# A change to a kernel

A Trainium2 kernel in raw Bass. Each change is traced through the code before it is run; then its result is given, and at the end why.

## The inputs

From the reference program:

~~~python
D_MODEL = 1024
BATCH = 1
SEQ = 256
DEPTH = 1
MIX_WIDTH = D_MODEL
MOBA_HEAD_DIM = 64
MOBA_WIDTH = MIX_WIDTH // 2
MOBA_HEADS = MOBA_WIDTH // MOBA_HEAD_DIM
MOBA_BLOCK = 256
MOBA_TOPK = 3
MOBA_Q_CHUNK = 64
GDN_HEAD_DIM = 128
GDN_WIDTH = MIX_WIDTH - MOBA_WIDTH
GDN_HEADS = GDN_WIDTH // GDN_HEAD_DIM
GDN_CONV = 4
GDN_CHUNK = 64
N_GROUPS = 4
EXPERTS_PER_GROUP = 8
EXPERT_TOPK = 2
EXPERT_FF = D_MODEL // 4
RMS_EPS = 1e-6
IN_SPLITS = (MOBA_WIDTH, MOBA_WIDTH, MOBA_WIDTH, 3 * GDN_WIDTH, GDN_WIDTH, GDN_HEADS, GDN_HEADS)
IN_PROJ_WIDTH = 3 * MOBA_WIDTH + 4 * GDN_WIDTH + 2 * GDN_HEADS
GRID_W = 64
CTX_LEN = 256
HEAD_DIM = 64
A_HEADS = 8
A_KV_HEADS = 2
A_WINDOW = 128
A_BLOCK = 128
B_HEADS = 8
NA_MAX_KH = 8
NA_KW = 16
NA_ROW_BLOCK = 2
A_WIDTH = A_HEADS * HEAD_DIM
A_KV_WIDTH = A_KV_HEADS * HEAD_DIM
B_WIDTH = B_HEADS * HEAD_DIM
MIX_WIDTH_2 = A_WIDTH + B_WIDTH
IN_COLS = A_WIDTH + 2 * A_KV_WIDTH + 3 * B_WIDTH
N_MOD = 6
ROPE_BASE = 10000.0
EPS = 1e-6
def setup_inputs(seed=0):
    out = dict(first_inputs(seed))
    for name, value in second_inputs(seed + 1).items():
        if name != "x":
            out[name + "_2"] = value
    return out
def setup_inputs(seed=0):
    import zlib
    import numpy as np
    out = dict(_drawn_inputs(seed))
    spreads = {}
    factors = {'gdn_norm': 3.549,
     'final_norm': 2.919,
     'b_mod_2': 3.455,
     'norm1_g_2': 6.725,
     'qn_a_2': 8.0,
     'kn_a_2': 8.0,
     'sink_a_2': 8.0,
     'qn_b_2': 8.0,
     'kn_b_2': 8.0,
     'rpb_b_2': 25.646,
     'on_a_2': 13.955,
     'on_b_2': 19.901,
     'norm2_g_2': 3.933}
    for name, (base, spread) in spreads.items():
        noise = np.random.default_rng([zlib.crc32(name.encode()), seed]).standard_normal(out[name].shape)
        drawn = base * np.exp(spread * noise) if base else spread * noise
        out[name] = __import__('jax').numpy.asarray(drawn.astype(out[name].dtype))
    for name, factor in factors.items():
        out[name] = (out[name] * factor).astype(out[name].dtype)
    return out
~~~

## The kernel

This version passes the check below. Parts that the changes do not touch are left out, as marked.

~~~python
from contextlib import ExitStack
import concourse.bass as bass
import numpy as np
from concourse import mybir
F32 = mybir.dt.float32
F32R = mybir.dt.float32r
I32 = mybir.dt.int32
ALU = mybir.AluOpType
ACT = mybir.ActivationFunctionType
AX = mybir.AxisListType.X
P = 128
T = 256
NB = T // P
D = 1024
KD = D // P
# ... lines 16 to 19 left out
GH, GD = 4, 128
# ... lines 21 to 26 left out
EPG = P // SLOTS
ROUNDS = T // SLOTS
PASSES = NE // EPG
GRID = 64
AH, BH, HD = 8, 8, 64
# ... lines 32 to 35 left out
SLOT = 2048
NS = 8
MU = 12
LEVELS = 7
OUTPUTS_AT, SINK_AT, DIVIDE_AT, SQUARES_AT, NORM_AT = 19, 20, 22, 24, 26
MOD_LEVELS, MOD_DELTA, MOD_MIXED = (0, 1, 2, 3, 4, 5, 6), (7, 8, 9), (10, 11)
def constants():
    cols, at = [], {}
# ... lines 44 to 46 left out
        at[name] = (sum(c.shape[1] for c in cols), a.shape[1])
# ... lines 48 to 86 left out
ROWS = {}
# ... lines 88 to 90 left out
    ROWS[_name] = _n
    _n += _k
N_ROWS = _n
def two_blocks(nc, consts, where, i, out):
    with ExitStack() as ctx:
        def sb(name, shape, dt=F32):
            return ctx.enter_context(nc.sbuf_tensor(name, shape, dt))
        def sem(name):
            return ctx.enter_context(nc.semaphore(name))
        C = sb("consts", [P, consts.shape[1]])
# ... lines 101 to 106 stand in the diff
        with ExitStack() as place:
            for name, first, shape in (("hidden_parts", 2048, [P, 2, 2, 512]), ("unit_parts0", 8192, [P, 2, SLOT]),
                                       ("unit_parts1", 13824, [P, 2, SLOT]), ("column_parts", 17920, [P, 2, KD, T]),
                                       ("unit_parts2", 22016, [P, 2, SLOT])):
                if first > end:
# ... lines 112 to 117 stand in the diff
        vc = sb("vec_cols", [P, N_ROWS])
        modT = sb("mod_cols", [P, 48, 2])
        modA = sb("mod_gains", [P, 3, KD])
        wr = sb("w_route", [P, KD, NR])
        qkn = sb("qk_gains", [P, 4, HD])
        head4 = sb("per_head4", [P, 2, 4])
        sink = sb("sinks", [P, AH])
        brow = sb("bmod_rows", [6 * KD, P])
        bcol = sb("bmod_cols", [P, 6 * KD])
        col = sb("small", [P, 512])
        def ar(a, *dims):
            n = int(np.prod(dims))
            v = arena[:, a:a + n]
            if len(dims) == 1:
# ... lines 132 to 138 stand in the diff
        g = ar(8192, GQKV, T)
        convin = ar(11264, GQKV, T + 3)
        bv, DU, PT = ar(11264, NB, GH, P), ar(12288, NB, GH, P), ar(13312, NB, GH, P)
        sq = ar(14372, 8, T)
        X, Y = ar(14372, NB, GH, P), ar(15396, NB, GH, P)
# ... lines 144 to 149 left out
        csil = ar(25380, KD, 32)
        rows = ar(25636, P)
# ... lines 152 to 177 left out
        bias = (ar(6144, BH, T), ar(2048, BH, T))
# ... lines 179 to 182 left out
        PSV = [ctx.enter_context(nc.psum_tensor(f"psv{n}", [P, 512], F32)) for n in range(3)]
        PSA = [ctx.enter_context(nc.psum_tensor(f"psa{n}", [P, 512], F32)) for n in range(3)]
        PSX = [ctx.enter_context(nc.psum_tensor(f"psx{n}", [P, 512], F32)) for n in range(2)]
# ... lines 186 to 191 stand in the diff
        s_pad0, s_pad1, s_pad2, s_bias_rows, bias_done = map(sem, ("s_pad0", "s_pad1", "s_pad2", "s_bias_rows", "bias_done"))
        v_ready, v_free, a_ready, a_free = map(sem, ("v_ready", "v_free", "a_ready", "a_free"))
        mod_ready, mod_copied = sem("mod_ready"), sem("mod_copied")
        power_req, power_done, dve_chain, act_chain = map(sem, ("power_req", "power_done", "dve_chain", "act_chain"))
        moe_unit_used, moe_onehots_picked = sem("moe_unit_used"), sem("moe_onehots_picked")
        unit_landed = [sem(f"unit_landed{n}") for n in range(NS)]
        expert_landed = [sem(f"expert_landed{n}") for n in range(MU)]
        unit2_landed = [sem(f"unit2_landed{n}") for n in range(NS)]
        squares_done, rows_normed, pad_done, silu_done, conv_done, qk_squares_done, qk_normed = map(
            sem, ("squares_done", "rows_normed", "pad_done", "silu_done", "conv_done", "qk_squares_done", "qk_normed"))
# ... lines 202 to 208 stand in the diff
            sem, ("route_exp_req", "route_exp_done", "chosen_done", "trips_ready"))
        moe_onehots_done, moe_tokens_ready, moe_tokens_copied, moe_scatter_ready, moe_scatter_copied, moe_gate_up_done, moe_silu_done, moe_hidden_done, moe_hidden_turned, moe_hidden_copied, moe_down_done, moe_down_copied, moe_sums_ready, moe_sums_added = map(
            sem, ("moe_onehots_done", "moe_tokens_ready", "moe_tokens_copied", "moe_scatter_ready", "moe_scatter_copied", "moe_gate_up_done", "moe_silu_done", "moe_hidden_done", "moe_hidden_turned", "moe_hidden_copied", "moe_down_done",
                  "moe_down_copied", "moe_sums_ready", "moe_sums_added"))
        scores2_done, exps2_done, turned2_done, probs2_copied, heads_squared = map(sem, ("scores2_done", "exps2_done", "turned2_done", "probs2_copied", "heads_squared"))
        upper_done, lower_done, columns_split = map(sem, ("upper_done", "lower_done", "columns_split"))
        qk2_normed, max2_done, sink_req, sink_exp_done, values2_done, values2_copied, heads_divided = map(
            sem, ("qk2_normed", "max2_done", "sink_req", "sink_exp_done", "values2_done", "values2_copied", "heads_divided"))
        mlp_gate_summed, mlp_up_summed = sem("mlp_gate_summed"), sem("mlp_up_summed")
        mlp_bank_ready, mlp_down_done, mlp_gate_done, mlp_hidden_done, mlp_sum_done, result_done, dbg = map(
            sem, ("mlp_bank_ready", "mlp_down_done", "mlp_gate_done", "mlp_hidden_done", "mlp_sum_done", "result_done", "dbg"))
# ... lines 220 to 222 left out
        gab = col[:, 8:24].rearrange("p (b n) -> p b n", b=NB)
        beta = col[:, 24:32].rearrange("p (b n) -> p b n", b=NB)
        gl = col[:, 32:40].rearrange("p (b n) -> p b n", b=NB)
# ... lines 226 to 230 left out
        gt = col[:, 76:100].rearrange("p (n b k) -> p n b k", n=3, b=NB)
        alog = col[:, 100:104]
# ... lines 233 to 245 left out
        def slot_of(n):
            return ring[:, n % NS, :]
        pre = []
        def unit512(lst, w, c0, ncols=512):
            kk = SLOT // ncols
            for k0 in range(0, KD, kk):
                lst.append((ncols, w[k0 * P:(k0 + kk) * P, c0:c0 + ncols].rearrange("(k p) n -> p k n", p=P)))
# ... lines 253 to 263 stand in the diff
            unit512(pre, w_out, n * 512)
        for n in MOD_MIXED:
            unit512(pre, w_mod, n * 512)
        w_in2 = i["w_in_2"].rearrange("l d n -> (l d) n")
        unit512(pre, w_in2, 512, 256)
# ... lines 269 to 281 left out
        def load_expert_unit(sp, n, e0):
            v = mview(n).rearrange("p (e n) -> p e n", e=EPG)
            if n < KD:
                up_half, pair = divmod(n, 4)
                src = (w_gate, w_up)[up_half][bass.ds(e0, EPG), :, :].rearrange("e (p k) f -> p e (k f)", k=KD)
                sp.dma_start(v, src[:, :, pair * 2 * FF:(pair + 1) * 2 * FF]).then_inc(expert_landed[n], 32)
            else:
                half, fc = divmod(n - KD, 2)
                src = w_down[bass.ds(e0, EPG), fc * P:(fc + 1) * P, half * 512:half * 512 + 512]
# ... lines 291 to 298 left out
        for c0 in (0, 1280, 768, 1792):
# ... lines 300 to 314 left out
        SB, TB = (PSA[0], PSA[1], PSA[2], PSV[2]), (PSV[0], PSV[1])
# ... lines 316 to 328 left out
        at = {}
        freed, freed2 = [], []
        @block.tensor
        def _(pe):
            def split_product(o, l, r, first, last):
                pe.matmul(o, l[0], r[0], start=first, stop=False)
                pe.matmul(o, l[1], r[0], start=False, stop=False)
                return pe.matmul(o, l[0], r[1], start=False, stop=last)
            nv = na = nu = 0
            def v_bank():
                nonlocal nv
                nv += 1
                if nv > 3:
                    pe.wait_ge(v_free, nv - 3)
                return PSV[(nv - 1) % 3]
            def a_bank():
                nonlocal na
                na += 1
                if na > 3:
                    pe.wait_ge(a_free, na - 3)
                return PSA[(na - 1) % 3]
            def unit(k=1):
                nonlocal nu
                got = []
                for _ in range(k):
                    pe.wait_ge(unit_landed[nu % NS], 16 * (nu // NS + 1))
                    ncols, src = pre[nu]
                    got.append(slot_view(nu, ncols, src))
                    nu += 1
                return got
            ident = c("ident")
# ... lines 360 to 379 left out
            pe.transpose(bank[:, 0:KD], rows[0:KD, :], ident[0:KD, 0:KD]).then_inc(v_ready, 1)
            keep_busy(6)
            pe.wait_ge(rows_normed, 1)
            turn(hn)
            pe.wait_ge(v_free, nv)
            pe.wait_ge(a_free, na)
            def cols_T(units):
                for pair in range(2):
                    bank = a_bank()
                    for cc in range(2):
                        for k in range(KD):
                            w = units[k // 4][:, k % 4, (2 * pair + cc) * P:(2 * pair + cc + 1) * P]
                            mm = pe.matmul(bank[:, cc * T:(cc + 1) * T], w, hT[:, k, :],
# ... lines 393 to 408 stand in the diff
                units = unit(2)
                bank = mod_bank(n)
                before = [m for m in range(n) if mod_bank(m) is bank]
                if before:
                    pe.wait_ge(mod_copied, before[-1] + 1)
                for r in range(2):
                    for j in range(4):
                        k = 4 * r + j
                        mm = pe.matmul(bank[32 * j:32 * j + 32, :], csil[:, k, :], units[r][:, j, :],
                                       start=(r == 0), stop=(r == 1))
                mm.then_inc(mod_ready, 1)
                freed.extend([(mod_ready, n + 1)] * 2)
            def mod_sums(n):
# ... lines 422 to 426 left out
                mm.then_inc(v_ready, 1)
                if n in (4, 5, 10, 11):
                    bank = v_bank()
                    pe.matmul(bank[:], c("sumrow"), mod_part(n), start=True, stop=True).then_inc(v_ready, 1)
                at["mod", n] = nv
            def mod_tiles(tiles):
                for m, n in enumerate(tiles):
                    mod_products(n)
# ... lines 435 to 457 stand in the diff
                mm = pe.matmul(bank[:, 4 * b:4 * b + 4], c("upto"), gl[:, b, :], start=True, stop=True)
            mm.then_inc(v_ready, 1)
            pe.wait_ge(decay_rows_done, 1)
            for b in range(NB):
# ... lines 462 to 471 stand in the diff
                bank = v_bank()
                for h in range(GH):
                    mm = pe.transpose(bank[:, h * P:(h + 1) * P], g[:, 8 + h, b * P:(b + 1) * P], ident)
                mm.then_inc(v_ready, 1)
# ... lines 476 to 478 left out
            mm.then_inc(v_ready, 1)
            for b in range(NB):
# ... lines 481 to 484 left out
                mm.then_inc(v_ready, 1)
                at["BT"] = nv
                bank = v_bank()
                for h in range(GH):
# ... lines 489 to 512 stand in the diff
                            mm = pe.matmul(bank[:, h * P:(h + 1) * P], Y[:, b, h, :], Wm[:, b, h, :],
                                           start=True, stop=True)
                        mm.then_inc(a_ready, 1)
                    bank = a_bank()
# ... lines 517 to 519 left out
                    mm.then_inc(a_ready, 1)
            def moba_scores(h):
                if h == 0:
                    pe.wait_ge(a_free, qk_at)
# ... lines 524 to 538 left out
            def moba_values(h, p_at):
                pe.wait_ge(v_free, p_at)
                q0 = MD * (h % 2)
                if h > 0 and h % 2 == 0:
                    pe.wait_ge(moba_values_copied, h // 2)
# ... lines 544 to 548 left out
                mm.then_inc(moba_values_done, 1)
            prev_p = None
            for n in range(LEVELS + 1):
                if n < LEVELS:
                    level_w(n)
                    w_at = nv
                moba_scores(n)
# ... lines 556 to 562 stand in the diff
                    mod_sums(MOD_LEVELS[n])
            moba_values(MH - 1, prev_p)
            pe.wait_ge(a_free, na)
            bank = v_bank()
            for h in range(GH):
                mm = pe.matmul(bank[:, h * P:(h + 1) * P], Y[:, 0, h, :], bv[:, 0, h, :], start=True, stop=True)
            mm.then_inc(v_ready, 1)
# ... lines 570 to 575 left out
            mm.then_inc(v_ready, 1)
# ... lines 577 to 750 left out
            def unit2(n):
                pe.wait_ge(unit2_landed[n % NS], 16 * (n // NS + 1))
                ncols, src = post[n]
# ... lines 754 to 797 left out
            def scores2(p):
                steps = []
                for n in (2 * p, 2 * p + 1):
# ... lines 801 to 804 left out
                    if kind == 0:
                        r0, ch, kch, qT, kT, kcT = HD * (h // 4), h % 4, 0, qaT, kaT, kcaT
                        plain, masked = (0, P) if b == 0 else (P, 0)
# ... lines 808 to 906 left out
            def hidden(w, bank, fc, t_0, t_1):
                for k in range(KD):
                    hi, lo = (w_[:, k, fc * P:(fc + 1) * P] for w_ in w)
# ... lines 910 to 959 left out
        def _(sp):
            for b in range(NB):
                sp.dma_start(xres[:, b, :], i["x"][0, b * P:(b + 1) * P, :]).then_inc(s_x[b], 16)
            v = lambda name: i[name]
            def stream(first, end):
                for n in range(first, end):
# ... lines 966 to 971 stand in the diff
                              ("norm2", v("norm2_g_2").rearrange("l (c p) -> (l c) p", p=P)),
                              ("on_a", v("on_a_2").rearrange("l (c p) -> (l c) p", p=P)),
                              ("on_b", v("on_b_2").rearrange("l (c p) -> (l c) p", p=P)),
                              ("conv", v("conv_w").rearrange("l i (c p) -> (l i c) p", p=P)),
# ... lines 976 to 980 left out
                sp.dma_start(rows[r0:r0 + src.shape[0], :], src).then_inc(s_gain if name == "attn" else s_rows, 16)
                if name == "attn":
                    stream(0, 2)
            sp.dma_start(brow[:], v("b_mod_2").rearrange("l (n c) -> (l n) c", c=P)).then_inc(s_rows, 16)
            stream(2, 4)
            sp.dma_start(C[:, FIRST:], i["consts"][:, FIRST:]).then_inc(s_const, 16)
            sp.dma_start(head4[:, 0, :], v("A_log").broadcast_to((P, 4))).then_inc(s_small, 16)
# ... lines 988 to 991 left out
            for which in range(2):
                c0 = (2 + 3 * which) * D
# ... lines 994 to 1035 left out
        def _(act):
            na = 0
            nch = 0
            def link(ins):
                nonlocal nch
                nch += 1
                ins.then_inc(act_chain, 1)
                act.wait_ge(act_chain, nch)
# ... lines 1044 to 1053 left out
            def turned(dst, scale=None, shift=None, pairs=(1, 3)):
                for kp in pairs:
                    bank = a_take()
                    for kk in range(2):
# ... lines 1058 to 1063 left out
                        else:
                            ins = act.activation(dst[:, k, :], b_, ACT.Identity, scale=scale[:, k:k + 1],
                                                 bias=shift[:, k:k + 1])
                    ins.then_inc(a_free, 1)
            for b in range(NB):
                act.wait_ge(s_x[b], 16)
# ... lines 1070 to 1080 stand in the diff
                act.activation(convin[:, 2 * n:2 * n + 2, 3:], bank[:].rearrange("p (c t) -> p c t", c=2),
                               ACT.Copy).then_inc(a_free, 1)
            def conv_silu(n):
                act.wait_ge(conv_done, n + 1)
                act.activation(g[:, 4 * n:4 * n + 4, :], g[:, 4 * n:4 * n + 4, :], ACT.Silu).then_inc(silu_done, 1)
            def conv_squares(n):
                act.wait_ge(silu_done, n + 1)
                act.activation(sq[:, 4 * n:4 * n + 4, :], g[:, 4 * n:4 * n + 4, :], ACT.Square).then_inc(qk_squares_done, 1)
            def moba_inputs(n):
# ... lines 1090 to 1116 stand in the diff
                    act.wait_ge(v_ready, at["mod", n - 2])
                act.activation(mod_part(n), mod_bank(n)[:], ACT.Copy).then_inc(mod_copied, 1)
            act.wait_ge(log_decay_done, 2)
            act.activation(gam[:], Gc[:], ACT.Exp).then_inc(decay_exp_done, 1)
            act.wait_ge(decay_arg_done, 1)
# ... lines 1122 to 1134 stand in the diff
            def moba_exp(h):
                act.wait_ge(moba_max_done, h + 1)
                if h >= 2:
                    act.wait_ge(v_ready, at["E", h - 2])
                for b in range(NB):
                    s0, n = b * P, (b + 1) * P
                    ins = act.activation(mE[:, h % 2, s0:s0 + n], mS[:, h % 2, s0:s0 + n], ACT.Exp,
                                         bias=mmax[:, 2 * (h % 2) + b:2 * (h % 2) + b + 1],
                                         accum_out=msum[:, 2 * (h % 2) + b:2 * (h % 2) + b + 1])
                ins.then_inc(moba_exp_done, 1)
            def x_moba(pair):
                act.wait_ge(moba_values_done, 2 * pair + 2)
                act.activation(mixT[:, pair, :], PSX[0][:, 0:T], ACT.Copy).then_inc(moba_values_copied, 1)
# ... lines 1148 to 1211 left out
            for b in range(NB):
                for r2 in range(2):
                    src = bass.AP(tensor=rpb_pad.tensor, offset=(7 - 2 * b - r2) * GRID,
# ... lines 1215 to 1262 left out
            def upper(q):
                kind, n = mlp[q]
                u_ = at["mlp"] + 3 * n + kind
# ... lines 1266 to 1292 left out
        def _(dve):
            nv = nch = nrs = nsq = 0
            vec = nc.vector
            def link(ins):
                nonlocal nch
                nch += 1
                ins.then_inc(dve_chain, 1)
                dve.wait_ge(dve_chain, nch)
# ... lines 1301 to 1328 left out
            def normed(src, dst):
# ... lines 1330 to 1335 left out
                ins.then_inc(rows_normed, 1)
            def heads(v, n=GH):
                return v.rearrange("p (h j) -> p h j", h=n)
            def spread(v, n):
                return v.unsqueeze(2).broadcast_to((P, v.shape[1], n))
            bank = v_take()
            vec.tensor_copy(vc[:, 0:KD], bank[:, 0:KD]).then_inc(v_free, 1)
# ... lines 1343 to 1348 stand in the diff
                for cc in range(4 * n, 4 * n + 4):
                    w = [vc[:, ROWS["conv"] + r * GQKV + cc:ROWS["conv"] + r * GQKV + cc + 1] for r in range(TAPS)]
                    link(vec.tensor_scalar(g[:, cc, :], convin[:, cc, 0:T], w[0], None, ALU.mult))
                    for r in range(1, TAPS):
                        ins = vec.scalar_tensor_tensor(g[:, cc, :], convin[:, cc, r:r + T], w[r], g[:, cc, :],
                                                       ALU.mult, ALU.add)
                        if r < TAPS - 1 or cc < 4 * n + 3:
                            link(ins)
                ins.then_inc(conv_done, 1)
            bank = v_take()
            vec.tensor_copy(vc[:, KD:], bank[:, KD:N_ROWS])
# ... lines 1360 to 1366 stand in the diff
            vec.tensor_copy(gab[:, 1, :], bank[:, 0:8]).then_inc(v_free, 1)
            dve.wait_ge(v_free, nv)
            dve.wait_ge(s_small, 16 * 7)
            dtb = head4[:, 1, :].unsqueeze(1).broadcast_to((P, NB, 4))
# ... lines 1371 to 1377 stand in the diff
            def qk_norm1(n):
                dve.wait_ge(a_free, at["sums"] - 2 + 2 * n)
                dve.wait_ge(silu_done, n + 1)
                link(vec.reciprocal(sq[:, 4 * n:4 * n + 4, :], sq[:, 4 * n:4 * n + 4, :]))
# ... lines 1382 to 1392 stand in the diff
                for h in range(GH):
                    ins = vec.tensor_scalar(grows[:, b, h * P:(h + 1) * P], c("upto"), gl[:, b, h:h + 1], None, ALU.mult)
            ins.then_inc(decay_rows_done, 1)
# ... lines 1396 to 1402 stand in the diff
            vec.tensor_scalar(nbeta[:], beta[:], -1.0, None, ALU.mult).then_inc(log_decay_done, 1)
            def mod_cols(n):
                bank = v_take()
                vec.tensor_tensor(modT[:, 4 * n:4 * n + 4, :], bank[:, 0:8].rearrange("p (k r) -> p k r", k=4),
                                  bcol[:, 4 * n:4 * n + 4].unsqueeze(2).broadcast_to((P, 4, 2)),
                                  ALU.add).then_inc(v_free, 1)
                if n in (4, 5, 10, 11):
# ... lines 1410 to 1413 left out
                    vec.tensor_tensor(gv, gv, bank[:], ALU.add).then_inc(v_free, 1)
            for b in range(NB):
                bank = v_take()
                if b == 0:
                    dve.wait_ge(log_decay_done, 2)
# ... lines 1419 to 1421 left out
                for h in range(GH):
                    ins = vec.scalar_tensor_tensor(DU[:, b, h, :], bank[:, h * P:(h + 1) * P], Gc[:, b, h:h + 1],
                                                   c("future"), ALU.subtract, ALU.subtract)
                ins.then_inc(v_free, 1)
            dve.wait_ge(decay_exp_done, 1)
            vec.scalar_tensor_tensor(bgam, beta[:, 1, :], -1.0, gam[:, 1, :], ALU.mult, ALU.mult).then_inc(decay_arg_done, 1)
            for b in range(NB):
                bank = v_take()
                vec.tensor_tensor(bv[:, b], heads(bank[:]), spread(beta[:, b, :], P), ALU.mult).then_inc(v_free, 1)
            bank = v_take()
            dve.wait_ge(decay_exp_done, 2)
            vec.tensor_tensor(kdec[:], heads(bank[:]), spread(kd, P), ALU.mult).then_inc(v_free, 1)
            dve.wait_ge(decay_done, 1)
            for b in range(NB):
                bank = v_take()
# ... lines 1437 to 1447 stand in the diff
                bank = v_take()
                if h >= 2:
                    dve.wait_ge(moba_exp_done, h - 1)
                vec.scalar_tensor_tensor(mS[:, h % 2, :], bank[:, 0:384], MD ** -0.5, c("causal"),
                                         ALU.mult, ALU.add).then_inc(v_free, 1)
# ... lines 1453 to 1466 left out
            def moba_turned(h):
                bank = v_take()
                if h >= 2:
                    dve.wait_ge(moba_values_done, h - 1)
# ... lines 1471 to 1477 stand in the diff
                if n < LEVELS:
                    mod_cols(MOD_LEVELS[n])
            bank = v_take()
# ... lines 1481 to 1514 left out
            for hp in range(2):
                bank = v_take()
                vec.tensor_scalar(mixT[:, 4 + 2 * hp:6 + 2 * hp, :], bank[:].rearrange("p (h t) -> p h t", h=2),
                                  vc[:, ROWS["gdn"]:ROWS["gdn"] + 1], None, ALU.mult).then_inc(v_free, 1)
            nsq += 2
            dve.wait_ge(squares_done, nsq)
            rsqrt(ss5[:, 0:2], rs5[:, 0:2], D)
            for b in range(NB):
                ins = vec.tensor_scalar(hnc[:, b, :], hnc[:, b, :], rs5[:, b:b + 1], None, ALU.mult)
            ins.then_inc(rows_normed, 1)
# ... lines 1525 to 1530 stand in the diff
                    for kp in (2 * half, 2 * half + 1):
                        bank = v_take()
                        vec.tensor_copy(xT[:, 2 * kp:2 * kp + 2, :],
# ... lines 1534 to 1659 left out
            for n in range(2):
# ... lines 1661 to 1663 left out
                for w_ in range(2):
                    def part(v_, w__):
# ... lines 1666 to 1751 left out
            for n in range(NT + 4):
                if n < NT:
# ... lines 1754 to 1756 left out
                    src = SB[n % 4][:]
# ... lines 1758 to 1796 left out
            def lower(q):
                dve.wait_ge(upper_done, q + 1)
                kind, n = mlp[q]
                hi, lo = (unit_parts[q % 3][:, m, :] for m in range(2))
                vec.tensor_tensor(lo, slot_of(NPRE + at["mlp"] + 3 * n + kind), hi, ALU.subtract).then_inc(lower_done, 1)
            def split_columns(b):
                dve.wait_ge(v_free, nv)
                dve.wait_ge(a_free, at["h", b])
                hi, lo = (col_parts[:, m, :, b * P:(b + 1) * P] for m in range(2))
# ... lines 1806 to 1824 left out
            for n in range(FP):
# ... lines 1826 to 1839 left out
                hi, lo = hid_parts[:, n % 2, 0, :], hid_parts[:, n % 2, 1, :]
# ... lines 1841 to 1855 left out
        def _(pool):
            nrs = 0
            pl = nc.gpsimd
            def power(dst):
# ... lines 1860 to 1862 left out
                pl.tensor_tensor(dst, dst, c("neghalf")[:, 0:dst.shape[1]], ALU.pow).then_inc(power_done, 1)
            pl.memset(csil[:], 0.0).then_inc(csil_ready, 1)
            pl.memset(convin[:, :, 0:TAPS - 1], 0.0).then_inc(pad_done, 1)
            pl.memset(padr[0:BH, :], 0.0).then_inc(s_pad0, 1)
# ... lines 1867 to 1869 left out
            pool.dma_start(padr[0:BH, 48:48 + 15 * 64].rearrange("h (r c) -> h r c", c=64)[:, :, 0:31],
                           i["rpb_b_2"].rearrange("l h r c -> (l h) r c")).then_inc(s_pad1, 16)
# ... lines 1872 to 1881 stand in the diff
                if n >= 2:
                    pool.wait_ge(v_ready, at["W", n - 2])
                mask = c(f"level{n}").unsqueeze(1).broadcast_to((P, NB * GH, P))
                pl.tensor_tensor(BTm[:, n % 2].rearrange("p b (h j) -> p (b h) j", h=GH),
                                 BT.rearrange("p b (h j) -> p (b h) j", h=GH), mask, ALU.mult).then_inc(level_masked, 1)
# ... lines 1887 to 1891 left out
            for b in range(NB):
                mask = c("columns")[:, b * T:(b + 1) * T].unsqueeze(1).broadcast_to((P, BH, T))
                pl.tensor_tensor(bias[b], bias[b], mask, ALU.add).then_inc(bias_done, 1)
# ... lines 1895 to 1918 left out
~~~

## The check

Each version is built for the chip and then run in the instruction-level simulator with its race detector on. The run must end, and the outputs must be finite and agree with the reference within bounds. A version can fail by a data race, a semaphore race, a deadlock, NaN or inf, wrong values, a read of memory that it has not written, or a refusal by the build. The simulator fills memory that was never written with NaN and refuses most reads of bytes that still belong to an earlier tile.

## Change 1, to the kernel above

~~~diff
--- before.py
+++ after.py
@@ -101,6 +101,9 @@
         def c(name):
             a, n = where[name]
             return C[:, a:a + n]
+        with ExitStack() as place:
+            ring_parts = place.enter_context(nc.sbuf_tensor("ring_parts", [P, NS, SLOT], F32R))
+            row_lo = place.enter_context(nc.sbuf_tensor("row_lo", [P, KD, T], F32R))
         ring = sb("ring", [P, NS, SLOT])
         xres = sb("residual", [P, NB, D])
         parts, end = {}, 0
@@ -112,6 +115,16 @@
                     place.enter_context(nc.sbuf_tensor(f"before_{name}", [P, first - end], F32))
                 parts[name] = place.enter_context(nc.sbuf_tensor(name, shape, F32R))
                 end = first + int(np.prod(shape[1:]))
+        first, end = {}, 0
+        with ExitStack() as place:
+            for name, at_, shape in (("first_upper0", 0, [P, SLOT]), ("row_hi", 2048, [P, KD, T]),
+                                     ("first_upper2", 20004, [P, SLOT]), ("first_upper1", 22308, [P, SLOT])):
+                if at_ > end:
+                    place.enter_context(nc.sbuf_tensor(f"before_{name}", [P, at_ - end], F32))
+                first[name] = place.enter_context(nc.sbuf_tensor(name, shape, F32R))
+                end = at_ + int(np.prod(shape[1:]))
+        row_hi = first["row_hi"]
+        first_upper = [first[f"first_upper{n}"] for n in range(3)]
         hid_parts, col_parts = parts["hidden_parts"], parts["column_parts"]
         unit_parts = [parts[f"unit_parts{n}"] for n in range(3)]
         arena = sb("arena", [P, 28836])
@@ -132,7 +145,7 @@
                 return v
             names = "abcd"[:len(dims)]
             return v.rearrange(f"p ({' '.join(names)}) -> p {' '.join(names)}", **dict(zip(names[1:], dims[1:])))
-        hn, hT = ar(0, NB, D), ar(2048, KD, T)
+        hn, hT = ar(0, NB, D), ar(20004, KD, T)
         Wm, u = ar(0, NB, GH, P), ar(1024, NB, GH, P)
         BTm = ar(17956, 2, NB, 512)
         qk, v_nat, z = ar(4096, 8, T), ar(6144, NB, 512), ar(7168, NB, 512)
@@ -186,6 +199,8 @@
         rpb_pad = nc.dram_tensor("rpb_pad", (BH, 1024), F32, kind="Internal").ap()
         out_sum_ready, out_sum_added = sem("out_sum_ready"), sem("out_sum_added")
         gained, route_gained, logits_ready, logits_taken = map(sem, ("gained", "route_gained", "logits_ready", "logits_taken"))
+        first_upper_done, first_lower_done, first_rows_used, row_hi_done, row_split = map(
+            sem, ("first_upper_done", "first_lower_done", "first_rows_used", "row_hi_done", "row_split"))
         s_ident, s_const, s_gain, s_gate, s_rows, s_small, s_wr = map(sem, ("s_ident", "s_const", "s_gain", "s_gate", "s_rows", "s_small", "s_wr"))
         s_x = [sem(f"s_x{b}") for b in range(NB)]
         s_ctx, s_fin_bc, s_ffn_bc, s_out = map(sem, ("s_ctx", "s_fin_bc", "s_ffn_bc", "s_out"))
@@ -202,7 +217,7 @@
         log_decay_done, decay_rows_done, decay_exp_done, decay_arg_done, decay_done, csil_ready, csil_done, softplus_req, softplus_done = map(
             sem, ("log_decay_done", "decay_rows_done", "decay_exp_done", "decay_arg_done", "decay_done", "csil_ready", "csil_done", "softplus_req",
                   "softplus_done"))
-        inverse_started, level_masked, moba_values_done, moba_values_copied = map(sem, ("inverse_started", "level_masked", "moba_values_done", "moba_values_copied"))
+        level_masked, moba_values_done, moba_values_copied = map(sem, ("level_masked", "moba_values_done", "moba_values_copied"))
         moba_max_done, moba_exp_done, moba_probs_done, delta_out_done, first_block_done, attention_added = map(
             sem, ("moba_max_done", "moba_exp_done", "moba_probs_done", "delta_out_done", "first_block_done", "attention_added"))
         route_exp_req, route_exp_done, chosen_done, trips_ready = map(
@@ -253,11 +268,15 @@
         w_in = i["w_in"].rearrange("l d n -> (l d) n")
         w_mod = i["w_mod_2"].rearrange("l d n -> (l d) n")
         w_out = i["w_out"].rearrange("l d n -> (l d) n")
-        for c0 in (1536, 2048, 2560):
-            unit512(pre, w_in, c0)
+        unit512(pre, w_in, 1536)
         pre.append((8, w_in[:, 3584:3592].rearrange("(k p) n -> p k n", p=P)))
-        for c0 in (1024, 0, 512, 3072):
-            unit512(pre, w_in, c0)
+        FIRST_SPLIT = len(pre)
+        for c0 in (2048, 2304, 2560, 2816):
+            unit512(pre, w_in, c0, 256)
+        unit512(pre, w_in, 1024)
+        for c0 in (0, 256, 512, 768):
+            unit512(pre, w_in, c0, 256)
+        unit512(pre, w_in, 3072)
         for n in range(MOD_MIXED[0]):
             unit512(pre, w_mod, n * 512)
         for n in range(2):
@@ -393,16 +412,49 @@
                                            start=(k == 0), stop=(k == KD - 1))
                     mm.then_inc(a_ready, 1)
                 freed.extend([(a_ready, na)] * 2)
-            def rows_nat(units, take, ready, ncols=512, blocks=range(NB)):
-                for b in blocks:
+            def rows_nat(units, take, ready, ncols=512):
+                for b in range(NB):
                     bank = take()
                     for k in range(KD):
                         per = KD // len(units)
                         mm = pe.matmul(bank[:, 0:ncols], hT[:, k, b * P:(b + 1) * P], units[k // per][:, k % per, :],
                                        start=(k == 0), stop=(k == KD - 1))
                     mm.then_inc(ready, 1)
-                if b == NB - 1:
-                    freed.extend([(ready, nv if ready is v_ready else na)] * len(units))
+                freed.extend([(ready, nv if ready is v_ready else na)] * len(units))
+            def split_unit():
+                nonlocal nu
+                pe.wait_ge(first_lower_done, nu - FIRST_SPLIT + 1)
+                ncols, src = pre[nu]
+                parts_ = (first_upper[(nu - FIRST_SPLIT) % 3][:], ring_parts[:, nu % NS, :])
+                nu += 1
+                return [v.rearrange("p (k n) -> p k n", n=ncols) for v in parts_]
+            def split_cols():
+                hi, lo = split_unit()
+                bank = a_bank()
+                for cc in range(2):
+                    for k in range(KD):
+                        mm = split_product(bank[:, cc * T:(cc + 1) * T], [w[:, k, cc * P:(cc + 1) * P] for w in (hi, lo)],
+                                           [r[:, k, :] for r in (row_hi, row_lo)], k == 0, k == KD - 1)
+                mm.then_inc(a_ready, 1)
+                freed.append((a_ready, na))
+            rows_used = 0
+            def split_rows(take, ready):
+                nonlocal rows_used
+                banks = [take(), take()]
+                for part in range(2):
+                    hi, lo = split_unit()
+                    for b in range(NB):
+                        for kk in range(4):
+                            k = 4 * part + kk
+                            mm = split_product(banks[b][:], [r[:, k, b * P:(b + 1) * P] for r in (row_hi, row_lo)],
+                                               [w[:, kk, :] for w in (hi, lo)], k == 0, k == KD - 1)
+                        if part == 1:
+                            mm.then_inc(ready, 1)
+                    if part == 0:
+                        mm.then_inc(first_rows_used, 1)
+                        rows_used += 1
+                        freed.append((first_rows_used, rows_used))
+                freed.append((ready, nv if ready is v_ready else na))
             def mod_products(n):
                 if n == 0:
                     pe.wait_ge(csil_done, 1)
@@ -435,23 +487,24 @@
                     if m > 0:
                         mod_sums(n - 1)
                 mod_sums(tiles[-1])
-            for n in range(3):
-                cols_T(unit(2))
-                if n == 0:
-                    pe.wait_ge(s_rows, 16 * len(ROWS))
-                    bank = v_bank()
-                    pe.transpose(bank[:, 0:N_ROWS], rows[0:N_ROWS, :], ident[0:N_ROWS, 0:N_ROWS])
-                    pe.transpose(bank[:, N_ROWS:N_ROWS + 6 * KD], brow[:],
-                                 ident[0:6 * KD, 0:6 * KD]).then_inc(v_ready, 1)
+            cols_T(unit(2))
+            pe.wait_ge(s_rows, 16 * len(ROWS))
+            bank = v_bank()
+            pe.transpose(bank[:, 0:N_ROWS], rows[0:N_ROWS, :], ident[0:N_ROWS, 0:N_ROWS])
+            pe.transpose(bank[:, N_ROWS:N_ROWS + 6 * KD], brow[:], ident[0:6 * KD, 0:6 * KD]).then_inc(v_ready, 1)
             rows_nat(unit(1), v_bank, v_ready, 8)
+            pe.wait_ge(row_split, 1)
+            for _ in range(4):
+                split_cols()
             pe.wait_ge(s_const, 16)
             for n in range(4):
                 pe.wait_ge(qk_squares_done, n // 2 + 1)
                 bank = a_bank()
                 pe.matmul(bank[:], c("ones"), sq[:, 2 * n:2 * n + 2, :], start=True, stop=True).then_inc(a_ready, 1)
             at["sums"] = na
-            rows_nat(unit(2), v_bank, v_ready)
-            cols_T(unit(2))
+            split_rows(v_bank, v_ready)
+            split_cols()
+            split_cols()
             pe.wait_ge(log_decay_done, 1)
             bank = v_bank()
             for b in range(NB):
@@ -462,10 +515,11 @@
                 bank = v_bank()
                 pe.matmul(bank[:], c("ones"), grows[:, b, :],
                           start=True, stop=True).then_inc(v_ready, 1)
-            cols_T(unit(2))
+            split_cols()
+            split_cols()
             qk_at = na
-            z_units = unit(2)
-            rows_nat(z_units, a_bank, a_ready, blocks=(0,))
+            split_rows(a_bank, a_ready)
+            at["z"] = na
             pe.wait_ge(silu_done, 3)
             pe.wait_ge(qk_normed, 2)
             for b in range(NB):
@@ -489,24 +543,30 @@
                     mm = pe.matmul(bank[:, h * P:(h + 1) * P], g[:, 4 + h, b * P:(b + 1) * P],
                                    g[:, h, b * P:(b + 1) * P], start=True, stop=True)
                 mm.then_inc(v_ready, 1)
-            rows_nat(z_units, a_bank, a_ready, blocks=(1,))
-            at["z"] = na
+            mod_products(MOD_LEVELS[0])
             def level_w(n):
                 pe.wait_ge(level_masked, n + 1)
-                if n == 0:
-                    pe.wait_ge(inverse_started, 2)
-                else:
+                if n > 0:
                     pe.wait_ge(a_free, na)
                 for b in range(NB):
                     bank = v_bank()
                     for h in range(GH):
-                        mm = pe.matmul(bank[:, h * P:(h + 1) * P], BTm[:, n % 2, b, h * P:(h + 1) * P], X[:, b, h, :],
-                                       start=True, stop=True)
+                        masked = BTm[:, n % 2, b, h * P:(h + 1) * P]
+                        if n == 0:
+                            mm = pe.transpose(bank[:, h * P:(h + 1) * P], masked, ident)
+                        else:
+                            mm = pe.matmul(bank[:, h * P:(h + 1) * P], masked, X[:, b, h, :], start=True, stop=True)
                     mm.then_inc(v_ready, 1)
                 at["W", n] = nv
             def level_xy(n, w_at):
                 pe.wait_ge(v_free, w_at)
                 for b in range(NB):
+                    if n == 0:
+                        bank = a_bank()
+                        for h in range(GH):
+                            mm = pe.transpose(bank[:, h * P:(h + 1) * P], X[:, b, h, :], ident)
+                        mm.then_inc(a_ready, 1)
+                        continue
                     if n < LEVELS - 1:
                         bank = a_bank()
                         for h in range(GH):
@@ -556,7 +616,8 @@
                 if n > 0:
                     moba_values(n - 1, prev_p)
                 if n < LEVELS:
-                    mod_products(MOD_LEVELS[n])
+                    if n > 0:
+                        mod_products(MOD_LEVELS[n])
                     level_xy(n, w_at)
                 prev_p = moba_turn(n)
                 if n < LEVELS:
@@ -966,6 +1027,9 @@
                     ncols, src = pre[n]
                     if n >= NS:
                         sp.wait_ge(*freed[n - NS])
+                    if n == FIRST_SPLIT + 12 + NS:
+                        for b in range(NB):
+                            sp.dma_start(xres[:, b, :], i["x"][0, b * P:(b + 1) * P, :]).then_inc(s_x[b], 16)
                     sp.dma_start(slot_view(n, ncols, src), src).then_inc(unit_landed[n % NS], 16)
             for name, src in (("attn", v("attn_norm").rearrange("l (c p) -> (l c) p", p=P)),
                               ("norm1", v("norm1_g_2").rearrange("l (c p) -> (l c) p", p=P)),
@@ -1070,11 +1134,19 @@
                 act.activation(hn[:, b, :], xres[:, b, :], ACT.Square, accum_out=ss[:, b:b + 1]).then_inc(squares_done, 1)
             act.wait_ge(v_free, 1)
             turned(hT, vc[:, ROWS["attn"]:ROWS["attn"] + KD])
-            act.wait_ge(s_const, 16)
-            act.wait_ge(csil_ready, 1)
-            act.wait_ge(v_free, 4)
-            act.activation(csil[:, :, 0], vc[:, ROWS["c"]:ROWS["c"] + KD], ACT.Silu)
-            act.activation(csil[:, :, 1], vc[:, ROWS["c_ctx"]:ROWS["c_ctx"] + KD], ACT.Silu).then_inc(csil_done, 1)
+            act.wait_ge(v_free, 3)
+            act.wait_ge(a_free, 2)
+            act.activation(row_hi[:], hT, ACT.Copy).then_inc(row_hi_done, 1)
+            def first_upper_part(s):
+                u_ = FIRST_SPLIT + s
+                act.wait_ge(unit_landed[u_ % NS], 16 * (u_ // NS + 1))
+                if s >= 2:
+                    act.wait_ge(*freed[u_ - 3])
+                if s == 2:
+                    act.wait_ge(row_split, 1)
+                act.activation(first_upper[s % 3][:], slot_of(u_), ACT.Copy).then_inc(first_upper_done, 1)
+            first_upper_part(0)
+            first_upper_part(1)
             act.wait_ge(pad_done, 1)
             def conv_inputs(n):
                 bank = a_take()
@@ -1090,27 +1162,43 @@
                 bank = a_take()
                 act.activation(qk[:, 2 * n:2 * n + 2, :], bank[:].rearrange("p (c t) -> p c t", c=2),
                                ACT.Copy).then_inc(a_free, 1)
-            for n in range(4):
-                conv_inputs(n)
+            conv_inputs(0)
+            conv_inputs(1)
+            act.wait_ge(s_const, 16)
+            act.wait_ge(csil_ready, 1)
+            act.wait_ge(v_free, 4)
+            act.activation(csil[:, :, 0], vc[:, ROWS["c"]:ROWS["c"] + KD], ACT.Silu)
+            act.activation(csil[:, :, 1], vc[:, ROWS["c_ctx"]:ROWS["c_ctx"] + KD], ACT.Silu).then_inc(csil_done, 1)
+            first_upper_part(2)
             conv_silu(0)
             conv_squares(0)
+            conv_inputs(2)
+            first_upper_part(3)
+            act.wait_ge(softplus_req, 1)
+            link(act.activation(gt[:, 1, :, :], gt[:, 1, :, :], ACT.Exp, scale=-1.0))
+            act.activation(gt[:, 1, :, :], gt[:, 1, :, :], ACT.Ln, bias=c("ones")[:, 0:1])
+            act.activation(beta[:], gab[:, :, 4:8], ACT.Sigmoid)
+            act.activation(alog[:], head4[:, 0, :], ACT.Exp).then_inc(softplus_done, 1)
+            conv_inputs(3)
+            first_upper_part(4)
             conv_inputs(4)
+            first_upper_part(5)
             conv_silu(1)
             conv_squares(1)
             conv_inputs(5)
+            first_upper_part(6)
             for n in range(4):
                 bank = a_take()
                 act.activation(sq[:, 2 * n:2 * n + 2, :], bank[:].rearrange("p (c t) -> p c t", c=2), ACT.Sqrt,
                                scale=(float(GD) if n < 2 else 1.0),
                                bias=(c("epsq") if n < 2 else c("epsk"))).then_inc(a_free, 1)
-            act.wait_ge(softplus_req, 1)
-            link(act.activation(gt[:, 1, :, :], gt[:, 1, :, :], ACT.Exp, scale=-1.0))
-            act.activation(gt[:, 1, :, :], gt[:, 1, :, :], ACT.Ln, bias=c("ones")[:, 0:1])
-            act.activation(beta[:], gab[:, :, 4:8], ACT.Sigmoid)
-            act.activation(alog[:], head4[:, 0, :], ACT.Exp).then_inc(softplus_done, 1)
+            first_upper_part(7)
             conv_silu(2)
+            first_upper_part(8)
             moba_inputs(0)
+            first_upper_part(9)
             moba_inputs(1)
+            first_upper_part(10)
             def x_mod(n):
                 act.wait_ge(mod_ready, n + 1)
                 if n >= 2:
@@ -1122,13 +1210,14 @@
             act.activation(kd[:], kd_arg[:], ACT.Exp).then_inc(decay_exp_done, 1)
             act.activation(DU[:], DU[:], ACT.Exp).then_inc(decay_done, 1)
             moba_inputs(2)
+            first_upper_part(11)
             moba_inputs(3)
             for b in range(NB):
                 bank = a_take()
                 act.activation(z[:, b, :], bank[:], ACT.Silu).then_inc(a_free, 1)
             def level_xy(n):
                 for b in range(NB):
-                    for dst in ([X] if n < LEVELS - 1 else []) + [Y]:
+                    for dst in ([X] if 0 < n < LEVELS - 1 else []) + [Y]:
                         bank = a_take()
                         act.activation(dst[:, b, :, :], bank[:].rearrange("p (h j) -> p h j", h=GH),
                                        ACT.Copy).then_inc(a_free, 1)
@@ -1343,6 +1432,16 @@
             normed(xres, hn)
             dve.wait_ge(v_free, 1)
             turned(hT, vc[:, ROWS["attn"]:ROWS["attn"] + KD])
+            def first_lower_part(s):
+                dve.wait_ge(first_upper_done, s + 1)
+                u_ = FIRST_SPLIT + s
+                vec.tensor_tensor(ring_parts[:, u_ % NS, :], slot_of(u_), first_upper[s % 3][:],
+                                  ALU.subtract).then_inc(first_lower_done, 1)
+            dve.wait_ge(row_hi_done, 1)
+            dve.wait_ge(rows_normed, 1)
+            vec.tensor_tensor(row_lo[:], hT, row_hi[:], ALU.subtract).then_inc(row_split, 1)
+            first_lower_part(0)
+            first_lower_part(1)
             dve.wait_ge(pad_done, 1)
             def conv(n):
                 dve.wait_ge(a_free, 2 + 2 * (n + 1))
@@ -1360,7 +1459,7 @@
             vec.tensor_copy(bcol[:], bank[:, N_ROWS:N_ROWS + 6 * KD]).then_inc(v_free, 1)
             dve.wait_ge(v_free, nv)
             conv(0)
-            conv(1)
+            first_lower_part(2)
             bank = v_take()
             vec.tensor_copy(gab[:, 0, :], bank[:, 0:8]).then_inc(v_free, 1)
             bank = v_take()
@@ -1371,7 +1470,18 @@
             link(vec.tensor_tensor(gt[:, 0], gab[:, :, 0:4], dtb, ALU.add))
             link(vec.scalar_tensor_tensor(gt[:, 1], gt[:, 0], -1.0, gt[:, 0], ALU.mult, ALU.max))
             vec.tensor_scalar(gt[:, 2], gt[:, 0], 0.0, None, ALU.max).then_inc(softplus_req, 1)
+            first_lower_part(3)
+            dve.wait_ge(softplus_req, 1)
+            dve.wait_ge(softplus_done, 1)
+            link(vec.tensor_tensor(gt[:, 0], gt[:, 1], gt[:, 2], ALU.add))
+            vec.scalar_tensor_tensor(gl[:], gt[:, 0], -1.0, alog.unsqueeze(1).broadcast_to((P, NB, 4)),
+                                     ALU.mult, ALU.mult).then_inc(log_decay_done, 1)
+            conv(1)
+            first_lower_part(4)
+            first_lower_part(5)
             conv(2)
+            first_lower_part(6)
+            first_lower_part(7)
             dve.wait_ge(s_wr, 32)
             vec.tensor_tensor(wr[:], wr[:], vc[:, ROWS["ffn"]:ROWS["ffn"] + KD].unsqueeze(2).broadcast_to((P, KD, NR)),
                               ALU.mult).then_inc(route_gained, 1)
@@ -1382,11 +1492,7 @@
                 vec.tensor_tensor(g[:, 4 * n:4 * n + 4, :], g[:, 4 * n:4 * n + 4, :], sq[:, 4 * n:4 * n + 4, :],
                                   ALU.mult).then_inc(qk_normed, 1)
             qk_norm1(0)
-            dve.wait_ge(softplus_req, 1)
-            dve.wait_ge(softplus_done, 1)
-            link(vec.tensor_tensor(gt[:, 0], gt[:, 1], gt[:, 2], ALU.add))
-            vec.scalar_tensor_tensor(gl[:], gt[:, 0], -1.0, alog.unsqueeze(1).broadcast_to((P, NB, 4)),
-                                     ALU.mult, ALU.mult).then_inc(log_decay_done, 1)
+            first_lower_part(8)
             dve.wait_ge(log_decay_done, 1)
             dve.wait_ge(s_const, 16)
             for b in range(NB):
@@ -1396,7 +1502,10 @@
             for b in range(NB):
                 bank = v_take()
                 vec.tensor_copy(v_nat[:, b, :], bank[:]).then_inc(v_free, 1)
+            first_lower_part(9)
+            first_lower_part(10)
             qk_norm1(1)
+            first_lower_part(11)
             bank = v_take()
             vec.tensor_copy(Gc[:], bank[:, 0:8].rearrange("p (b n) -> p b n", b=NB)).then_inc(v_free, 1)
             dve.wait_ge(v_free, nv)
@@ -1437,11 +1546,11 @@
                 vec.tensor_tensor(heads(BT[:, b, :]), heads(bank[:]), DU[:, b], ALU.mult).then_inc(v_free, 1)
                 bank = v_take()
                 vec.tensor_tensor(PT[:, b], heads(bank[:]), DU[:, b], ALU.mult).then_inc(v_free, 1)
-            def level_w():
+            def level_w(dst):
                 for b in range(NB):
                     bank = v_take()
                     for h in range(GH):
-                        ins = vec.scalar_tensor_tensor(Wm[:, b, h, :], bank[:, h * P:(h + 1) * P],
+                        ins = vec.scalar_tensor_tensor(dst[:, b, h, :], bank[:, h * P:(h + 1) * P],
                                                        nbeta[:, b, h:h + 1], c("ident"), ALU.mult, ALU.add)
                     ins.then_inc(v_free, 1)
             def moba_max(h):
@@ -1471,7 +1580,7 @@
                 vec.tensor_copy(mP[:, h % 2, :], bank[:, 0:384]).then_inc(v_free, 1)
             for n in range(LEVELS + 1):
                 if n < LEVELS:
-                    level_w()
+                    level_w(X if n == 0 else Wm)
                 moba_max(n)
                 moba_norm(n)
                 moba_turned(n)
@@ -1525,6 +1634,8 @@
             for m in range(2 * NB):
                 half, b = divmod(m, 2)
                 dve.wait_ge(out_sum_ready, m + 1)
+                if half == 0:
+                    dve.wait_ge(s_x[b], 32)
                 xv = xres[:, b, half * 512:half * 512 + 512]
                 vec.tensor_tensor(xv, xv, out_banks[m][:], ALU.add).then_inc(out_sum_added, 1)
                 if b == NB - 1:
@@ -1872,10 +1983,6 @@
             pool.wait_ge(s_pad1, 16)
             pool.dma_start(rpb_pad, padr[0:BH, :]).then_inc(s_pad2, 16)
             pool.wait_ge(s_const, 16)
-            pool.wait_ge(qk_normed, 2)
-            start = c("ident").unsqueeze(1).broadcast_to((P, NB * GH, P))
-            for dst in (X, Y):
-                pl.tensor_copy(dst.rearrange("p b h j -> p (b h) j"), start).then_inc(inverse_started, 1)
             for n in range(LEVELS):
                 if n == 0:
                     pool.wait_ge(v_free, at["BT"])
~~~

### Trace

1. The diff, hunk by hunk.
   - Allocation: `ring_parts` and `row_lo` (F32R) lie under `ring` and `residual`. `first_upper0/1/2` and `row_hi` lie under the arena at 0, 22308, 20004 and 2048. `hT` moves from 2048 to 20004.
   - Semaphores: five are added (`first_upper_done`, `first_lower_done`, `first_rows_used`, `row_hi_done`, `row_split`) and `inverse_started` goes.
   - `pre`: reordered, some units 256 columns wide, `FIRST_SPLIT` taken.
   - PE: `split_unit`, `split_cols`, `split_rows`; z is done whole; `mod_products(0)` moves earlier; level 0 uses transposes.
   - SP: `xres` is reloaded at n = FIRST_SPLIT + 20.
   - ACT: `row_hi`, twelve `first_upper_part` calls, csil and softplus moved, level 0 writes only Y.
   - DVE: `row_lo`, twelve `first_lower_part` calls, softplus tail moved, `level_w(X)` at 0, a wait on `s_x` 32.
   - Pool: the identity fills of X and Y go.

2. Unit list. `unit512(pre, w_in, 1536)` gives units 0 and 1, the gate unit is 2, so FIRST_SPLIT = 3. The 256-column calls have kk = 8 and give one unit each: s = 0..3 are units 3..6, the v pair is s = 4, 5, the four q/k units are s = 6..9, and z is s = 10, 11. The total is 15, as before (6 + 1 + 8).

3. Aliases. `ring_parts` holds 8*2048 words, as `ring` does; `row_lo` holds 8*256 = 2048 words, equal to `residual` 2*1024. The arena pieces: 0..2048 over `hn`, 2048..4096 for `row_hi`, 20004..22052 over the new `hT`, 22308..24356. Does `first_upper2` overwrite `hT` while it is read? At s = 2, ACT waits `freed[2]`, the gate product, which is PE's last read of `hT`, and `row_split`, which covers the DVE read. That closes. The owner of 22308..24356 stands in left-out lines.

4. Does `first_upper_part(0)` overwrite `hn` too soon? ACT waits `v_free` 3 and `a_free` 2, which follow the consumption of all turned banks, so the transposes of `hn` are finished. Closed.

5. Reload of `xres`. n = 23 first waits `freed[15]`, which is (mod_ready, 1). The Trainium skill's TensorE page says matmuls complete in program order, so every read of `row_lo` is over. DVE waits `s_x[b]` 32 before its addition. Closed.

6. Accumulation. In `split_rows` each of two banks starts at k = 0 and stops at k = 7, with separate banks per b. In `split_cols` the two column groups share a bank one after the other, and group 0 is finished before group 1 starts, so clearing the bits costs nothing. F32R operands come from F32R tensors written by ACT and DVE.

7. X and Y without the fills. DVE writes X after `v_take` of a bank PE filled after `qk_normed` 2, so `sq` is free; Y comes from X transposed through ACT. Transposing the masked BT and applying nbeta plus the identity is the level 0 result for X = I. Closed.

8. Queue order: can the first products run? a-banks are turned 1, 2; unsplit columns 3, 4; split columns 5..8; sums 9..12; q/k 13..16; z 17, 18. ACT does `row_hi`, upper 0 and 1, conv_inputs 0 and 1, csil, upper 2. DVE does `row_lo`, lower 0 and 1, the v4 copy, conv(0) with `a_free` 4, lower 2, gab, softplus_req. ACT upper 3 needs `a_ready` 5, and PE has that after lower 0. These run.

9. Middle trips. ACT answers softplus, reads bank 6, does upper 4. DVE does lower 3, the tail with `log_decay_done` = 1, conv(1) with `a_free` 6, lower 4. ACT conv_inputs(4), upper 5 (`a_ready` 7), silu 1, bank 8, upper 6 (`a_ready` 8), four Sqrt, upper 7. Upper 7 needs `first_rows_used` 1, which needs lower 4 and the sums. It is met. Upper 8 needs v_ready of the v rows, upper 9 needs `a_ready` 13, upper 10 needs `a_ready` 14 with lower 7. All are met.

10. Last trips on ACT. After `first_upper_part(10)` the queue reads, outside the body of `x_mod`: `act.wait_ge(log_decay_done, 2)`, gam Exp, `act.wait_ge(decay_arg_done, 1)`, kd Exp, DU Exp, `moba_inputs(2)`, and only then `first_upper_part(11)`. At the first of these waits `first_upper_done` stands at 11, for s = 0..10.

11. Last trips on DVE. After lower 8 come the decay rows, v_nat, `first_lower_part(9)`, `first_lower_part(10)`, `qk_norm1(1)`, then `first_lower_part(11)`, whose first line is `dve.wait_ge(first_upper_done, s + 1)`, a wait for 12. Behind it stand the Gc copy and `vec.tensor_scalar(nbeta[:], ...).then_inc(log_decay_done, 1)`.

12. Does anything else raise `log_decay_done` to 2? The printed increments are two: the `gl` one, already counted as 1, and the `nbeta` one behind the blocked wait. ACT uses the value 2 to know that Gc is in SBUF for gam, and the Gc copy also stands behind lower 11, so the second increment belongs there.
    Does anything else raise `first_upper_done`? Only `first_upper_part`, and its twelfth call is behind ACT's wait. Both engines take their waits in queue order. The cycle is closed: ACT waits for nbeta, DVE for upper 11. PE then stops in the z rows at lower 11, so no third engine helps.

13. Weighing. Aliases, the reload, the accumulation flags and the level 0 change hold as far as the printed lines go; the owner of 22308..24356 stays open. The ACT/DVE cycle occurs on every schedule, before the delta levels start. The forecast is a deadlock.

Verdict before the run: it deadlocks (chance of passing: 3 in 100).

### Result

The version deadlocked.

~~~text
DeadlockException: Deadlock detected!
simulate(): machine quiescent with 24 timeline(s) still parked — deadlock:
  core 0 I-3579: parked on SemWait { wait: SyncWait { sync_type: semaphore, id: 108, ant_name: Some("first_rows_used"), wait_mode: sem_ge_imm, wait_value: Some(2), wait_reg: None }, receive_overhead_ns: 0 }
  core 0 I-3950: parked on SemWait { wait: SyncWait { sync_type: semaphore, id: 176, ant_name: Some("log_decay_done"), wait_mode: sem_ge_imm, wait_value: Some(2), wait_reg: None }, receive_overhead_ns: 8 }
  core 0 I-4764: parked on SemWait { wait: SyncWait { sync_type: semaphore, id: 106, ant_name: Some("first_upper_done"), wait_mode: sem_ge_imm, wait_value: Some(12), wait_reg: None }, receive_overhead_ns: 7 }
  core 0 I-5927: parked on SemWait { wait: SyncWait { sync_type: semaphore, id: 130, ant_name: Some("v_free"), wait_mode: sem_ge_imm, wait_value: Some(17), wait_reg: None }, receive_overhead_ns: 35 }
[cut]
~~~

## Trying a fix

Steps 10 to 12 found this fault. The parked wait for `log_decay_done` 2 is ACT's, and the one for `first_upper_done` 12 is DVE's. A repair must let ACT write part 11 before it waits for the decay values; nothing in that part needs them.

~~~diff
--- before.py
+++ after.py
@@ -1200,4 +1200,5 @@
             moba_inputs(1)
             first_upper_part(10)
+            first_upper_part(11)
             def x_mod(n):
                 act.wait_ge(mod_ready, n + 1)
@@ -1211,5 +1212,4 @@
             act.activation(DU[:], DU[:], ACT.Exp).then_inc(decay_done, 1)
             moba_inputs(2)
-            first_upper_part(11)
             moba_inputs(3)
             for b in range(NB):
~~~

The moved call waits for `freed[11]`, which is `a_ready` 15. PE reaches it with lower 8, the decay rows, the two `v_nat` copies and `a_free` 12, none of which needs ACT's later work. DVE then passes lower 11 and raises `log_decay_done` to 2. The z banks need `a_free` 15, which `moba_inputs(2)` still gives. The open risk is an owner of 20004..22052 or 22308..24356 in left-out lines, or a race that the deadlock hid. Chance of passing: 75 in 100.

The patched version passed the check.

The pass confirms that the ACT/DVE cycle is gone and that the parts not printed bring no fault in this check; the patched version was not run on a chip. The patch cures the fault by reordering one call, with no wait added or dropped. With `first_lower_part(11)` still ahead of the `nbeta` line on DVE, ACT's decay exponentials cannot start before the third q/k product, which upper 11 awaits. The try says that a repair must let ACT write part 11 before it waits for the decay values; that is too strict, since the DVE side of the pair could be mended instead. Moving `first_lower_part(11)` just behind the `nbeta` line would not be enough: ACT also waits for `decay_arg_done` 1 before part 11, so the call would have to stand behind that increment as well, and before DVE takes the banks of `bv`, which PE fills after the z rows.

## Why change 1 failed

The rule comes from the code: an engine takes its waits in program order, so an increment placed behind a wait cannot help the engine that must release that wait. Before the change none of the `w_in` units was split between ACT and DVE; the printed `upper` and `lower` split only later ones. The DVE queue ran from `qk_norm1(1)` to the Gc copy with no wait for a part from ACT, and PE read the `w_in` units from the ring as they landed. A chip would hang too (not run); the Trainium skill's page on debugging hangs lists unsatisfiable semaphore waits as a cause.

The trace in hindsight. Steps 10 to 12 decided it.

Step 12 is false in one detail: "PE then stops in the z rows at lower 11". `split_rows` takes both banks first. The z banks are a-banks 17 and 18, and the second needs `a_free` 15, which `moba_inputs(2)` gives behind ACT's blocked wait. PE stops there, before part 0, as the parked wait on `first_rows_used` 2 confirms. The cycle is unaffected.

Step 3 left the owner of 22308..24356 open, since it stands in left-out lines. The patched version keeps that layout and passed, which settles the doubt for the check.

To carry over. When paired per-unit steps are threaded through two in-order engine queues, compare for each index the waits that precede it on both queues, the last index included, and look for an increment that sits behind the partner's wait.
